# A change to a kernel

A Trainium2 kernel in Tile for eight cores. Each change is traced through the code before it is run; then its result is given, and at the end why.

## The inputs

From the reference program:

~~~python
D_MODEL = 1024
BATCH = 1
SEQ = 1024
DEPTH = 1
N_HEADS = 16
HEAD_DIM = D_MODEL // N_HEADS
D_ATTN = N_HEADS * HEAD_DIM
BLOCK_Q = 128
SB_SCALE = HEAD_DIM ** -0.5
POOL_WINDOWS = (2, 4, 8, 16)
N_POOL_GROUPS = len(POOL_WINDOWS)
D_POOL = D_MODEL
POOL_GROUP_DIM = D_POOL // N_POOL_GROUPS
SPLITS = (D_ATTN, D_ATTN, D_ATTN, D_ATTN, D_POOL, D_POOL, D_MODEL, D_MODEL)
IN_COLS = sum(SPLITS)
EPS = 1e-6
kernel_name = "hybrid_stickbreak_pool_block"
_drawn_inputs = setup_float32
def setup_float32(seed: int = 0) -> dict:
    key = jax.random.key(0)
    ks = jax.random.split(key, 13)
    f32 = jnp.float32
    nrm = lambda k, shape, s: jax.random.normal(k, shape, f32) * s
    return {
        "x": nrm(ks[0], (BATCH, SEQ, D_MODEL), 1.0),
        "c": nrm(ks[1], (BATCH, D_MODEL), 1.0),
        "norm_gain": 1.0 + nrm(ks[2], (DEPTH, D_MODEL), 0.05),
        "w_ada": nrm(ks[3], (DEPTH, D_MODEL, 3 * D_MODEL), 0.5 * D_MODEL ** -0.5),
        "b_ada": nrm(ks[4], (DEPTH, 3 * D_MODEL), 0.01),
        "w_in": nrm(ks[5], (DEPTH, D_MODEL, IN_COLS), D_MODEL ** -0.5),
        "pool_w": nrm(ks[6], (DEPTH, N_POOL_GROUPS, POOL_GROUP_DIM, POOL_GROUP_DIM), POOL_GROUP_DIM ** -0.5),
        "pool_scale": 1.0 + nrm(ks[7], (DEPTH, D_POOL), 0.1),
        "w_branch_a": nrm(ks[8], (DEPTH, D_ATTN, D_MODEL), D_ATTN ** -0.5),
        "w_branch_b": nrm(ks[9], (DEPTH, D_POOL, D_MODEL), D_POOL ** -0.5),
        "w_out": nrm(ks[10], (DEPTH, D_MODEL, D_MODEL), D_MODEL ** -0.5),
        "final_gain": 1.0 + nrm(ks[11], (D_MODEL,), 0.05),
    }
def setup_float32(seed=0):
    import zlib
    import numpy as np
    out = dict(_drawn_inputs(seed))
    spreads = {}
    factors = {'norm_gain': 5.294, 'b_ada': 8.0, 'pool_scale': 5.329}
    for name, (base, spread) in spreads.items():
        noise = np.random.default_rng([zlib.crc32(name.encode()), seed]).standard_normal(out[name].shape)
        drawn = base * np.exp(spread * noise) if base else spread * noise
        out[name] = __import__('jax').numpy.asarray(drawn.astype(out[name].dtype))
    for name, factor in factors.items():
        out[name] = (out[name] * factor).astype(out[name].dtype)
    return out
def setup_inputs():
    return {k: jnp.asarray(v).astype(jnp.bfloat16) for k, v in setup_float32(0).items()}
~~~

## The kernel

This version passes the check below.

~~~python
from contextlib import ExitStack
import ml_dtypes
import numpy as np
from concourse import bass, mybir
from concourse.libnrt import PhysicalAddress, get_dma_mask_from_physical, logical_to_physical_core_id
BF = mybir.dt.bfloat16
F32 = mybir.dt.float32
AL = mybir.AluOpType
AF = mybir.ActivationFunctionType
EPS = 1e-6
ALL = ("core_a", "core_b", "hbm")
def input_shard_spec():
    return {
        "x": (None, ALL, None),
        "w_ada": (None, None, ALL),
        "b_ada": (None, ALL),
        "pool_scale": (None, ALL),
    }
def _bands():
    out = np.zeros((4, 128, 3, 128), np.float32)
    for g, win in enumerate((2, 4, 8, 16)):
        for t in range(128):
            for tp in range(128):
                if t - win < tp <= t:
                    out[g, tp, 0, t] = 1.0 / min(t + 1, win)
                    out[g, tp, 1, t] = 1.0 / win
                if t - win < tp - 128:
                    out[g, tp, 2, t] = 1.0 / win
            out[g, t, 0, t] -= 1.0
            out[g, t, 1, t] -= 1.0
    return out.astype(ml_dtypes.bfloat16)
def _pairsum():
    p = np.arange(128)
    return ((p[:, None] % 32) == (p[None, :] % 32)).astype(np.float32)
def kernel(tc, ins, outs):
    nc = tc.nc
    x, w_in = ins["x"], ins["w_in"]
    out = outs[0]
    sp, act, dve, pe, pool_e = nc.sync, nc.scalar, nc.vector, nc.tensor, nc.gpsimd
    bands_d = nc.inline_tensor(_bands(), name="bands")
    pair_d = nc.inline_tensor(_pairsum(), name="pairs")
    def after(load, producer, why="order of the DMA queue"):
        tc.add_manual_dep(load.ins, producer.ins.name, mybir.DependencyInfo(mybir.DependencyClass.Sync, mybir.DependencyReason.DATA), reason=why)
    with ExitStack() as st:
        cp = st.enter_context(tc.sbuf_pool(name="cp", bufs=1))
        wk = st.enter_context(tc.sbuf_pool(name="wk", bufs=3))
        pa = st.enter_context(tc.psum_pool(name="pa", bufs=2))
        pt = st.enter_context(tc.psum_pool(name="pt", bufs=2))
        st_k = ExitStack()
        pkq = st_k.enter_context(tc.psum_pool(name="pkq", bufs=4))
        modg = cp.tile([128, 8, 3], F32, name="modg")
        hg = [cp.tile([128, 8, 128], BF, name=f"hg{k}") for k in range(8)]
        dT = cp.tile([128, 8, 128], BF, name="dT")
        zb_all = cp.tile([128, 8, 128], BF, name="zb_all")
        sm_all = [cp.tile([128, 8, 128], BF, name=f"sm_all{g}") for g in range(2)]
        ga_all = cp.tile([128, 8, 128], BF, name="ga_all")
        y_all = [cp.tile([128, 8, 256], BF, name=f"y_all{i}") for i in range(4)]
        cst = cp.tile([8, 128], BF, name="cst")
        vst = cp.tile([12, 128], BF, name="vst")
        xo = cp.tile([128, 1024], BF, name="xo")
        wada = cp.tile([128, 8, 384], BF, name="wada")
        W = cp.tile([128, 8, 8, 128], BF, name="W")
        bands = cp.tile([128, 3, 128], BF, name="bands")
        pairs = cp.tile([128, 128], F32, name="pairs")
        w_ba = cp.tile([128, 8, 1024], BF, name="w_ba")
        w_bb = cp.tile([128, 8, 1024], BF, name="w_bb")
        w_o = cp.tile([128, 8, 1024], BF, name="w_o")
        pw = cp.tile([128, 4, 2, 256], BF, name="pw")
        fg = cp.tile([128, 256], BF, name="fg")
        ET = mybir.EngineType
        st2 = ExitStack()
        st2.enter_context(tc.manual_schedule(engines={ET.SP, ET.Activation, ET.DVE, ET.PE, ET.Pool}))
        warm = cp.tile([128, 1], F32, name="warm")
        epst = cp.tile([128, 1], F32, name="epst")
        zt = cp.tile([128, 512], BF, name="zt")
        dve.memset(zt[:], 0.0)
        dve.memset(warm[:], 1.0)
        dve.memset(epst[:], EPS)
        cmask = cp.tile([128, 1024], BF, name="cmask")
        dve.memset(cmask[:, 0:896], 0.0)
        dve.memset(cmask[:, 896:1024], 1.0)
        act.dma_start(out=cst[:], in_=ins["c"][0].rearrange("(a b) -> a b", a=8))
        act.activation(warm[:], warm[:], AF.Sqrt)
        sp.dma_start(out=xo[:], in_=x[0])
        sp.dma_start(out=wada[:], in_=ins["w_ada"][0].rearrange("(k p) c -> p k c", p=128))
        pid = nc.sync.partition_id()
        wv = w_in[0].rearrange("(k p) (g c) -> p k g c", p=128, g=8)
        def load_w(g, k0, nk):
            src = wv[:, k0:k0 + nk, g, bass.ds(pid * 128, 128)]
            return sp.dma_start(out=W[:, k0:k0 + nk, g, :], in_=src)
        kq_loads = [[load_w(1, k, 2), load_w(0, k, 2)] for k in range(0, 8, 2)]
        for g in (2, 3, 4, 5, 7, 6):
            load_w(g, 0, 8)
        sp.dma_start(out=bands[:], in_=bands_d[bass.ds(pid // 2, 1)].rearrange("a p j t -> (a p) j t"))
        sp.dma_start(out=pw[:], in_=ins["pool_w"][0].rearrange("g (k p) d -> p g k d", p=128))
        for wt_, nm in ((w_bb, "w_branch_b"), (w_o, "w_out"), (w_ba, "w_branch_a")):
            src = ins[nm][0].rearrange("(k p) d -> p k d", p=128)
            for i in range(4):
                sp.dma_start(out=wt_[:, 2 * i:2 * i + 2], in_=src[:, 2 * i:2 * i + 2])
        sp.dma_start(out=pairs[:], in_=pair_d[:])
        for c in range(4):
            sp.dma_start(out=fg[c * 32:(c + 1) * 32, :], in_=ins["final_gain"][None, c * 256:(c + 1) * 256].to_broadcast([32, 256]))
        ident = cp.tile([128, 128], BF, name="ident")
        pool_e.memset(ident[:], 0.0)
        pool_e.affine_select(out=ident[:], in_=ident[:], compare_op=AL.not_equal, fill=1.0, base=0, pattern=[[-1, 128]], channel_multiplier=1)
        pool_e.dma_start(out=vst[0:8, :], in_=ins["norm_gain"][0].rearrange("(a b) -> a b", a=8))
        pool_e.dma_start(out=vst[8:11, :], in_=ins["b_ada"][0].rearrange("(a b) -> a b", a=3))
        pool_e.dma_start(out=vst[11:12, :], in_=ins["pool_scale"][:, :])
        pool_e.affine_select(out=cmask[:, 896:1024], in_=cmask[:, 896:1024], compare_op=AL.is_ge, fill=0.0, base=0, pattern=[[1, 128]], channel_multiplier=-1)
        NOM = 6
        oms = [cp.tile([128, 1025], F32, name=f"om{i}") for i in range(NOM)]
        for t in oms:
            pool_e.memset(t[:, 1024:1025], 1.0)
        ones = cp.tile([128, 128], BF, name="ones")
        pool_e.memset(ones[:], 1.0)
        cc = st.enter_context(tc.collective(
            replica_groups=[list(range(8))],
            shared_outs=[modg[:], *[t[:] for t in hg], dT[:], zb_all[:], *[t[:] for t in sm_all], ga_all[:], *[t[:] for t in y_all]],
            sems=23))
        S = list(cc.sems)
        sqj = wk.tile([128, 1024], BF, name="w", bufs=4)
        ssq = cp.tile([128, 2], F32, name="ssq")
        rst = cp.tile([128, 1], F32, name="rst")
        sgc = cp.tile([128, 8], F32, name="sgc")
        sc = cp.tile([128, 8], BF, name="sc")
        cT = cp.tile([128, 8], F32, name="cT")
        vT = cp.tile([128, 12], F32, name="vT")
        pwm = pkq.tile([128, 512], F32, name="k")
        def warm_up(n, w=512):
            for _ in range(n):
                pe.matmul(pwm[:, 0:w], lhsT=zt[:, 0:128], rhs=zt[:, 0:w], start=True, stop=True)
        warm_up(5)
        ptc = pa.tile([128, 8], BF, name="acc")
        pe.transpose(ptc[:], cst[:], ident[0:8, 0:8])
        act.activation(sqj[:, 0:512], xo[:, 0:512], AF.Square, accum_out=ssq[:, 0:1])
        dve.tensor_tensor_reduce(sqj[:, 512:1024], xo[:, 512:1024], xo[:, 512:1024], 1.0 / 1024, EPS, AL.mult, AL.add, ssq[:, 1:2])
        dve.tensor_copy(cT[:], ptc[:])
        act.activation(rst[:], ssq[:, 0:1], AF.Sqrt, scale=1.0 / 1024, bias=ssq[:, 1:2])
        dve.reciprocal(rst[:], rst[:])
        act.activation(sgc[:], cT[:], AF.Sigmoid)
        xn = wk.tile([128, 1024], BF, name="w", bufs=4)
        pxT0 = pt.tile([128, 2, 128], BF, name="wt")
        pxT = pt.tile([128, 6, 128], BF, name="wt")
        for sl in (slice(0, 256), slice(256, 1024)):
            dve.tensor_scalar(xn[:, sl], xo[:, sl], rst[:], None, AL.mult)
        warm_up(3)
        warm_up(2, 128)
        for k in range(8):
            pe.transpose(pxT0[:, k, :] if k < 2 else pxT[:, k - 2, :], xn[:, k * 128:(k + 1) * 128], ident[:])
        hs = [cp.tile([128, 2, 128], BF, name=f"hs{i}") for i in range(4)]
        ev = [None] * 4
        ev[0] = dve.tensor_copy(hs[0][:], pxT0[:])
        dve.tensor_tensor(sc[:], cT[:], sgc[:], AL.mult)
        ev[1] = act.copy(hs[1][:], pxT[:, 0:2, :])
        ev[2] = dve.tensor_copy(hs[2][:], pxT[:, 2:4, :])
        ev[3] = act.copy(hs[3][:], pxT[:, 4:6, :])
        ptv = pa.tile([128, 12], BF, name="acc")
        pe.transpose(ptv[:], vst[:], ident[0:12, 0:12])
        dve.tensor_copy(vT[:], ptv[:])
        pm = pa.tile([128, 3], F32, name="acc")
        for j in range(3):
            for k in range(8):
                pe.matmul(pm[:, j:j + 1], lhsT=wada[:, k, j * 128:(j + 1) * 128], rhs=sc[:, k:k + 1], start=(k == 0), stop=(k == 7))
        mods = cp.tile([128, 3], F32, name="mods")
        emod = dve.tensor_tensor(mods[:], pm[:], vT[:, 8:11], AL.add)
        def send_h(i):
            cc.remote_dma_broadcast_einops(hg[i][:], hs[i // 2][:, i % 2, :], remote_sem=S[13 + i], repeat="R p t -> S p R t")
            cc.wait_inc(S[13 + i], 16, acquire=[hg[i][:]])
        send_h(0)
        cc.remote_dma_broadcast_einops(modg[:], mods[:], remote_sem=S[0], repeat="R p f -> S p R f")
        cc.wait_inc(S[0], 16, acquire=[modg[:]])
        for i in range(1, 8):
            send_h(i)
        for i, e in ((2, emod), (3, emod)):
            for ld in kq_loads[i]:
                after(ld, e)
        mg = modg[:].rearrange("p r i -> p (r i)")
        warm_up(6)
        Am = cp.tile([128, 8], F32, name="Am")
        dve.scalar_tensor_tensor(Am[:], mg[:, 8:16], 1.0, vT[:, 0:8], AL.add, AL.mult)
        def hT(k, r0, n):
            return hg[k][:, r0:r0 + n, :]
        for k in range(8):
            dve.tensor_scalar(hT(k, 0, 8), hT(k, 0, 8), Am[:, k:k + 1], mg[:, k:k + 1], AL.mult, AL.add)
        diag = wk.tile([128, 8, 128], BF, name="wT", bufs=4)
        for k in range(8):
            pool_e.tensor_scalar(diag[:, k, :], ident[:], mg[:, 16 + k:17 + k], None, AL.mult)
        for t in y_all:
            pool_e.memset(t[:].bitcast(F32), 0.0)
        kT = [cp.tile([128, 512], BF, name=f"kT{h}") for h in range(2)]
        qT = [cp.tile([128, 512], BF, name=f"qT{h}") for h in range(2)]
        pkqs = [(p_, pkq.tile([128, 512], F32, name="k"), g, hf) for p_, g, hf in ((kT[0], 1, 0), (kT[1], 1, 1), (qT[1], 0, 1), (qT[0], 0, 0))]
        for k in range(8):
            for _, p_, g, hf in pkqs:
                pe.matmul(p_[:], lhsT=W[:, k, g, :], rhs=hT(k, 4 * hf, 4), start=(k == 0), stop=(k == 7))
        for (d, p_, g, hf), eng in zip(pkqs, (dve.tensor_copy, act.copy, dve.tensor_copy, act.copy)):
            eng(d[:], p_[:])
        st_k.close()
        st_z = ExitStack()
        pz = st_z.enter_context(tc.psum_pool(name="pz", bufs=2))
        vt = [cp.tile([128, 4, 128], BF, name=f"vt{b}") for b in range(2)]
        ut = [cp.tile([128, 4, 128], BF, name=f"ut{b}") for b in range(2)]
        sza = cp.tile([128, 1024], BF, name="sza")
        szb = cp.tile([128, 1024], BF, name="szb")
        sm = [cp.tile([128, 2, 512], BF, name=f"sm{g}") for g in range(2)]
        dTo = cp.tile([128, 1024], BF, name="dTo")
        gate = cp.tile([128, 1024], BF, name="gate")
        def tok_units(g, dst):
            for b0 in range(0, 8, 4):
                p_ = pa.tile([128, 4, 128], F32, name="acc")
                for b in range(b0, b0 + 4):
                    for k in range(8):
                        pe.matmul(p_[:, b - b0, :], lhsT=hT(k, b, 1), rhs=W[:, k, g, :], start=(k == 0), stop=(k == 7))
                    if b == b0 + 1:
                        yield
                act.copy(dst[b0 // 4][:], p_[:])
                yield
        def proj_units(g, finish):
            for hf in range(2):
                p_ = pa.tile([128, 512], F32, name="acc")
                for k in range(8):
                    pe.matmul(p_[:], lhsT=W[:, k, g, :], rhs=hT(k, 4 * hf, 4), start=(k == 0), stop=(k == 7))
                    if k == 3:
                        yield
                finish(p_, hf)
                yield
        def silu_into(dst, scale=None):
            def finish(p_, hf):
                sg = wk.tile([128, 512], F32, name="sg", bufs=2)
                act.activation(sg[:], p_[:], AF.Sigmoid)
                d = dst[:, hf * 512:(hf + 1) * 512]
                if scale is None:
                    dve.tensor_tensor(d, p_[:], sg[:], AL.mult)
                else:
                    dve.scalar_tensor_tensor(d, p_[:], scale, sg[:], AL.mult, AL.mult)
            return finish
        def sig_into(g):
            def finish(p_, hf):
                act.activation(sm[g][:, hf, :], p_[:], AF.Sigmoid)
            return finish
        def pool_units():
            for hf in range(2):
                p_ = pa.tile([128, 512], F32, name="acc")
                for i in range(4):
                    b = 4 * hf + i
                    pe.matmul(p_[:, i * 128:(i + 1) * 128], lhsT=ut[hf][:, i, :], rhs=bands[:, 0 if b == 0 else 1, :], start=True, stop=(b == 0))
                    if b:
                        pe.matmul(p_[:, i * 128:i * 128 + 16], lhsT=ut[(b - 1) // 4][:, (b - 1) % 4, :], rhs=bands[:, 2, 0:16], start=False, stop=True)
                act.copy(dTo[:, hf * 512:(hf + 1) * 512], p_[:])
            yield
        def gate_units():
            for c in range(2):
                pg = pa.tile([128, 512], F32, name="acc")
                for k in range(4):
                    pe.matmul(pg[:, k * 128:(k + 1) * 128], lhsT=ones[:], rhs=diag[:, c * 4 + k, :], start=True, stop=True)
                act.copy(gate[:, c * 512:(c + 1) * 512], pg[:])
            yield
        def a2a(dst, src, sem):
            cc.remote_dma_broadcast_einops(dst[:], src[:].rearrange("p (s t) -> p s t", s=8), remote_sem=sem, rearrange="R p S t -> S p R t")
            cc.wait_inc(sem, 16, acquire=[dst[:]])
        def all_units():
            yield from tok_units(2, vt)
            yield from proj_units(3, silu_into(sza))
            yield from tok_units(4, ut)
            zb = proj_units(5, silu_into(szb, vT[:, 11:12]))
            for _ in range(2):
                yield next(zb)
            yield from pool_units()
            yield from zb
            yield from gate_units()
            yield from proj_units(7, sig_into(1))
            yield from proj_units(6, sig_into(0))
        units = all_units()
        done = [0]
        def fill(n):
            for _ in range(n):
                next(units, None)
                done[0] += 1
        def fill_to(n):
            fill(n - done[0])
        gao = cp.tile([128, 1024], BF, name="gao")
        cnt = [0]
        ws = {}
        wTs = {}
        def front(qb):
            if qb < 0:
                return
            n = (qb + 1) * 128
            zs = [pz.tile([128, 1024], F32, name="z") for _ in range(2)]
            for kb0 in range(0, qb + 1, 4):
                m = min(4, qb + 1 - kb0) * 128
                for h in range(2):
                    hp = slice(h * 64, (h + 1) * 64)
                    pe.matmul(zs[h][:, kb0 * 128:kb0 * 128 + m], lhsT=qT[qb // 4][hp, qb % 4 * 128:(qb % 4 + 1) * 128], rhs=kT[kb0 // 4][hp, 0:m], start=True, stop=True)
            ws[qb] = []
            for h in range(2):
                om = oms[cnt[0] % NOM]
                cnt[0] += 1
                lo = 1024 - n
                act.activation(om[:, lo:1024], zs[h][:, 0:n], AF.Sigmoid, scale=-0.125)
                rv = om[:, lo:1024][:, ::-1]
                dve.tensor_tensor_scan(out=rv, data0=rv, data1=cmask[:, lo:1024][:, ::-1], initial=1.0, op0=AL.mult, op1=AL.max)
                w = wk.tile([128, 1024], BF, name="w", bufs=4)
                pool_e.tensor_tensor(w[:, 0:n], om[:, lo + 1:1025], om[:, lo:1024], AL.subtract)
                ws[qb].append(w)
        def turn(qb):
            wTs[qb] = []
            for h in range(2):
                pw_ = pt.tile([128, 8, 128], BF, name="wt")
                for kb in range(qb + 1):
                    pe.transpose(pw_[:, kb, :], ws[qb][h][:, kb * 128:(kb + 1) * 128], ident[:])
                wT = wk.tile([128, 8, 128], BF, name="wT", bufs=4)
                (act.copy if h == 0 or qb > 3 else dve.tensor_copy)(wT[:, 0:qb + 1, :], pw_[:, 0:qb + 1, :])
                wTs[qb].append(wT)
        def av(qb):
            o = pa.tile([128, 128], F32, name="acc")
            for kb in range(qb + 1):
                for h in range(2):
                    hp = slice(h * 64, (h + 1) * 64)
                    pe.matmul(o[hp, :], lhsT=vt[kb // 4][:, kb % 4, hp], rhs=wTs[qb][h][:, kb, :], start=(kb == 0), stop=(kb == qb))
            dve.tensor_tensor(gao[:, qb * 128:(qb + 1) * 128], o[:], sza[:, qb * 128:(qb + 1) * 128], AL.mult)
        fill(1)
        front(7)
        fill(3)
        front(6)
        fill(4)
        front(5)
        for qb, n1, n2 in ((7, 2, 0), (6, 2, 0), (5, 2, 0), (4, 2, 0), (3, 1, 0), (2, 1, 0), (1, 1, 0), (0, 1, 0)):
            turn(qb)
            fill(n1)
            front(qb - 3)
            av(qb)
            fill(n2)
            if qb == 3:
                a2a(dT, dTo, S[5])
            if qb == 1:
                a2a(zb_all, szb, S[6])
        a2a(ga_all, gao, S[7])
        for k in range(8):
            dve.tensor_tensor(w_o[:, k, :], w_o[:, k, :], gate[:], AL.mult)
        fill_to(22)
        a2a(sm_all[1], sm[1].rearrange("p a b -> p (a b)"), S[8])
        fill(2)
        st_z.close()
        pc = st.enter_context(tc.psum_pool(name="pc", bufs=4))
        gb = [cp.tile([128, 4, 128], BF, name=f"gb{i}") for i in range(2)]
        for i in range(2):
            pmx = pc.tile([128, 4, 128], F32, name="c")
            for m in range(4 * i, 4 * i + 4):
                for kk in range(2):
                    pe.matmul(pmx[:, m - 4 * i, :], lhsT=pw[:, m // 2, kk, (m % 2) * 128:(m % 2 + 1) * 128], rhs=dT[:, (m // 2) * 2 + kk, :], start=(kk == 0), stop=(kk == 1))
            dve.tensor_tensor(gb[i][:], pmx[:], zb_all[:, 4 * i:4 * i + 4], AL.mult)
        fill(20)
        a2a(sm_all[0], sm[0].rearrange("p a b -> p (a b)"), S[12])
        act.activation(warm[:], warm[:], AF.Sqrt)
        parts = [slice(0, 96), slice(96, 128)]
        pbs = [cp.tile([128, 4, 128], F32, name=f"pbs{i}") for i in range(2)]
        mrg = [[cp.tile([128, 4, p_.stop - p_.start], BF, name=f"mrg{h}{i}") for i in range(2)] for h, p_ in enumerate(parts)]
        def branch_b(i):
            ps = pc.tile([128, 4, 128], F32, name="c")
            for m in range(4 * i, 4 * i + 4):
                for k in range(8):
                    pe.matmul(ps[:, m - 4 * i, :], lhsT=w_bb[:, k, m * 128:(m + 1) * 128], rhs=gb[k // 4][:, k % 4, :], start=(k == 0), stop=(k == 7))
            dve.tensor_tensor(pbs[i][:], ps[:], sm_all[1][:, 4 * i:4 * i + 4], AL.mult)
        def branch_a(h, i):
            ts_ = parts[h]
            n = ts_.stop - ts_.start
            ms = slice(4 * i, 4 * i + 4)
            ps = pc.tile([128, 4, n], F32, name="c")
            for m in range(4 * i, 4 * i + 4):
                for k in range(8):
                    pe.matmul(ps[:, m - 4 * i, :], lhsT=w_ba[:, k, m * 128:(m + 1) * 128], rhs=ga_all[:, k, ts_], start=(k == 0), stop=(k == 7))
            mt = wk.tile([128, 4, 96], F32, name="mt", bufs=2)
            dve.tensor_tensor(mt[:, :, 0:n], ps[:], sm_all[0][:, ms, ts_], AL.mult)
            dve.tensor_tensor(mrg[h][i][:], mt[:, :, 0:n], pbs[i][:, :, ts_], AL.add)
        py = {}
        def project(j, ks):
            t0 = 32 * j
            if j not in py:
                py[j] = (pa if j < 2 else pc).tile([128, 256], F32, name="acc" if j < 2 else "c")
                for c in range(4):
                    pe.matmul(py[j][c * 32:(c + 1) * 32, :], lhsT=ident[:, t0:t0 + 32], rhs=xo[:, c * 256:(c + 1) * 256], start=True, stop=False)
            m0 = t0 % 96
            for k in ks:
                for c in range(4):
                    pe.matmul(py[j][c * 32:(c + 1) * 32, :], lhsT=mrg[j // 3][k // 4][:, k % 4, m0:m0 + 32], rhs=w_o[:, k, c * 256:(c + 1) * 256], start=False, stop=(k == 7))
        ysum = [cp.tile([128, 1], F32, name=f"ysum{j}") for j in range(4)]
        def square(j):
            ysq = wk.tile([128, 256], BF, name="ysq", bufs=2)
            act.activation(ysq[:], py[j][:], AF.Square, accum_out=ysum[j][:])
        def finish(j):
            pss = pt.tile([128, 1], F32, name="wt")
            pe.matmul(pss[:], lhsT=pairs[:], rhs=ysum[j][:], start=True, stop=True)
            rs = wk.tile([128, 1], F32, name="rs", bufs=2)
            act.activation(rs[:], pss[:], AF.Sqrt, scale=1.0 / 1024, bias=epst[:])
            dve.reciprocal(rs[:], rs[:])
            dve.scalar_tensor_tensor(y_all[j][:, 0, :], py[j][:], rs[:], fg[:], AL.mult, AL.mult)
        sends = [(0, 0, 128, S[9]), (1, 0, 128, S[10]), (2, 0, 128, S[11]), (3, 0, 64, S[21]), (3, 64, 128, S[22])]
        def gather():
            for arm in tc.SwitchCoreId([ET.Pool]):
                rank = arm.logical % 8
                root = logical_to_physical_core_id(arm.logical - rank, arm.node_id_4)
                to = PhysicalAddress.from_phys(root, node_id=arm.node_id_4)
                assert to.rid == arm.pa.rid
                for j, p0, p1, sem in sends:
                    if rank:
                        cc.remote_dma(y_all[j][p0:p1, rank, :], y_all[j][p0:p1, 0, :], remote_sem=sem, pid=to.pnc, routing_id=to.rid, dma_engine_mask=get_dma_mask_from_physical(arm.pa.phys, root))
                    else:
                        peers = [logical_to_physical_core_id(arm.logical + r, arm.node_id_4) for r in range(1, 8)]
                        cc.wait_inc(sem, sum(get_dma_mask_from_physical(p, root).bit_count() for p in peers), acquire=[y_all[j][p0:p1, 1:8]])
        branch_b(0)
        branch_b(1)
        branch_a(0, 0)
        branch_a(0, 1)
        project(0, range(4))
        branch_a(1, 0)
        project(0, range(4, 8))
        square(0)
        project(1, range(8))
        square(1)
        finish(0)
        branch_a(1, 1)
        finish(1)
        project(2, range(8))
        square(2)
        project(3, range(8))
        finish(2)
        square(3)
        finish(3)
        gather()
        ov = out[0].rearrange("(r t) d -> t r d", t=128)
        for j in range(4):
            for c in range(4):
                sp.dma_start(out=ov[32 * j:32 * j + 32, :, c * 256:(c + 1) * 256], in_=y_all[j][c * 32:(c + 1) * 32])
        st2.close()
~~~

## The check

Each version is built for the chip and then run in the instruction-level simulator with its race detector on. The run must end, and the outputs must be finite and agree with the reference within bounds. A version can fail by a data race, a semaphore race, a deadlock, NaN or inf, wrong values, a read of memory that it has not written, or a refusal by the build. The simulator fills memory that was never written with NaN and refuses most reads of bytes that still belong to an earlier tile. Tile gives a tile its slot at its first write; tiles of one tag take their slots in the order in which the code first writes them, while other ready work may be reordered; a deadlock over slots is found when the kernel is built. The race detector takes semaphore waits and drains, with what follows from them, as order. Queue order serves between TensorE's matmuls and transposes, except in the row-tile case below; on another engine it does not order a compute instruction's write after an earlier compute instruction's read, whatever the distance. It also counts as data races, when nothing orders them, two engines on one PSUM bank and 32-partition quadrant, reads included; two matmuls from different row tiles of one tiling mode into one bank and quadrant; and two Pool instructions in which different Q7 cores both read or both write the same 16 partitions, the cores being counted from each operand's start partition. A wait on an engine's compute instruction covers its earlier compute instructions. Most reads of SBUF or PSUM bytes last written under another tensor's name are refused, padding included.

## Change 1, to the kernel above

~~~diff
--- before.py
+++ after.py
@@ -72,12 +72,12 @@
         st2.enter_context(tc.manual_schedule(engines={ET.SP, ET.Activation, ET.DVE, ET.PE, ET.Pool}))
         warm = cp.tile([128, 1], F32, name="warm")
         epst = cp.tile([128, 1], F32, name="epst")
-        zt = cp.tile([128, 512], BF, name="zt")
-        dve.memset(zt[:], 0.0)
+        cmask = cp.tile([128, 1024], BF, name="cmask")
+        dve.memset(cmask[:, 0:512], 0.0)
+        zt = cmask
         dve.memset(warm[:], 1.0)
         dve.memset(epst[:], EPS)
-        cmask = cp.tile([128, 1024], BF, name="cmask")
-        dve.memset(cmask[:, 0:896], 0.0)
+        dve.memset(cmask[:, 512:896], 0.0)
         dve.memset(cmask[:, 896:1024], 1.0)
         act.dma_start(out=cst[:], in_=ins["c"][0].rearrange("(a b) -> a b", a=8))
         act.activation(warm[:], warm[:], AF.Sqrt)
@@ -118,7 +118,7 @@
             shared_outs=[modg[:], *[t[:] for t in hg], dT[:], zb_all[:], *[t[:] for t in sm_all], ga_all[:], *[t[:] for t in y_all]],
             sems=23))
         S = list(cc.sems)
-        sqj = wk.tile([128, 1024], BF, name="w", bufs=4)
+        sqj = wk.tile([128, 1024], BF, name="w", bufs=6)
         ssq = cp.tile([128, 2], F32, name="ssq")
         rst = cp.tile([128, 1], F32, name="rst")
         sgc = cp.tile([128, 8], F32, name="sgc")
@@ -138,7 +138,7 @@
         act.activation(rst[:], ssq[:, 0:1], AF.Sqrt, scale=1.0 / 1024, bias=ssq[:, 1:2])
         dve.reciprocal(rst[:], rst[:])
         act.activation(sgc[:], cT[:], AF.Sigmoid)
-        xn = wk.tile([128, 1024], BF, name="w", bufs=4)
+        xn = wk.tile([128, 1024], BF, name="w", bufs=6)
         pxT0 = pt.tile([128, 2, 128], BF, name="wt")
         pxT = pt.tile([128, 6, 128], BF, name="wt")
         for sl in (slice(0, 256), slice(256, 1024)):
@@ -175,14 +175,15 @@
             for ld in kq_loads[i]:
                 after(ld, e)
         mg = modg[:].rearrange("p r i -> p (r i)")
-        warm_up(6)
+        warm_up(7)
         Am = cp.tile([128, 8], F32, name="Am")
         dve.scalar_tensor_tensor(Am[:], mg[:, 8:16], 1.0, vT[:, 0:8], AL.add, AL.mult)
         def hT(k, r0, n):
             return hg[k][:, r0:r0 + n, :]
         for k in range(8):
             dve.tensor_scalar(hT(k, 0, 8), hT(k, 0, 8), Am[:, k:k + 1], mg[:, k:k + 1], AL.mult, AL.add)
-        diag = wk.tile([128, 8, 128], BF, name="wT", bufs=4)
+        sm = [cp.tile([128, 2, 512], BF, name=f"sm{g}") for g in range(2)]
+        diag = sm[0][:].rearrange("p a (b c) -> p (a b) c", c=128)
         for k in range(8):
             pool_e.tensor_scalar(diag[:, k, :], ident[:], mg[:, 16 + k:17 + k], None, AL.mult)
         for t in y_all:
@@ -202,59 +203,79 @@
         ut = [cp.tile([128, 4, 128], BF, name=f"ut{b}") for b in range(2)]
         sza = cp.tile([128, 1024], BF, name="sza")
         szb = cp.tile([128, 1024], BF, name="szb")
-        sm = [cp.tile([128, 2, 512], BF, name=f"sm{g}") for g in range(2)]
         dTo = cp.tile([128, 1024], BF, name="dTo")
         gate = cp.tile([128, 1024], BF, name="gate")
+        T = {"pe": 0.0, "act": 1.3, "dve": 1.5, "pool": 0.0}
+        def on(eng, dur, ready=0.0):
+            T[eng] = max(T[eng], ready) + dur
+            return T[eng]
+        acc_free = [0.0, 0.0]
+        def acc_tile(shape):
+            acc_free.sort()
+            T["pe"] = max(T["pe"], acc_free.pop(0))
+            return pa.tile(shape, F32, name="acc")
         def tok_units(g, dst):
             for b0 in range(0, 8, 4):
-                p_ = pa.tile([128, 4, 128], F32, name="acc")
+                p_ = acc_tile([128, 4, 128])
                 for b in range(b0, b0 + 4):
                     for k in range(8):
                         pe.matmul(p_[:, b - b0, :], lhsT=hT(k, b, 1), rhs=W[:, k, g, :], start=(k == 0), stop=(k == 7))
-                    if b == b0 + 1:
+                    if b % 2:
+                        on("pe", 1.08)
+                        if b == b0 + 3:
+                            act.copy(dst[b0 // 4][:], p_[:])
+                            acc_free.append(on("act", 0.5, T["pe"] + 0.15))
                         yield
-                act.copy(dst[b0 // 4][:], p_[:])
-                yield
         def proj_units(g, finish):
             for hf in range(2):
-                p_ = pa.tile([128, 512], F32, name="acc")
+                p_ = acc_tile([128, 512])
                 for k in range(8):
                     pe.matmul(p_[:], lhsT=W[:, k, g, :], rhs=hT(k, 4 * hf, 4), start=(k == 0), stop=(k == 7))
-                    if k == 3:
+                    if k % 4 == 3:
+                        on("pe", 1.08)
+                        if k == 7:
+                            finish(p_, hf)
                         yield
-                finish(p_, hf)
-                yield
         def silu_into(dst, scale=None):
             def finish(p_, hf):
-                sg = wk.tile([128, 512], F32, name="sg", bufs=2)
+                sg = wk.tile([128, 512], BF, name="sg", bufs=2)
+                zc = wk.tile([128, 512], BF, name="zc", bufs=2)
                 act.activation(sg[:], p_[:], AF.Sigmoid)
-                d = dst[:, hf * 512:(hf + 1) * 512]
                 if scale is None:
-                    dve.tensor_tensor(d, p_[:], sg[:], AL.mult)
+                    act.copy(zc[:], p_[:])
                 else:
-                    dve.scalar_tensor_tensor(d, p_[:], scale, sg[:], AL.mult, AL.mult)
+                    act.activation(zc[:], p_[:], AF.Copy, scale=scale)
+                acc_free.append(on("act", 1.0, T["pe"] + 0.15))
+                pump()
+                dve.tensor_tensor(dst[:, hf * 512:(hf + 1) * 512], zc[:], sg[:], AL.mult)
+                on("dve", 0.35, T["act"] + 0.1)
             return finish
         def sig_into(g):
             def finish(p_, hf):
                 act.activation(sm[g][:, hf, :], p_[:], AF.Sigmoid)
+                acc_free.append(on("act", 0.5, T["pe"] + 0.15))
             return finish
         def pool_units():
             for hf in range(2):
-                p_ = pa.tile([128, 512], F32, name="acc")
+                p_ = acc_tile([128, 512])
                 for i in range(4):
                     b = 4 * hf + i
                     pe.matmul(p_[:, i * 128:(i + 1) * 128], lhsT=ut[hf][:, i, :], rhs=bands[:, 0 if b == 0 else 1, :], start=True, stop=(b == 0))
                     if b:
                         pe.matmul(p_[:, i * 128:i * 128 + 16], lhsT=ut[(b - 1) // 4][:, (b - 1) % 4, :], rhs=bands[:, 2, 0:16], start=False, stop=True)
+                on("pe", 0.4)
                 act.copy(dTo[:, hf * 512:(hf + 1) * 512], p_[:])
-            yield
+                acc_free.append(on("act", 0.5, T["pe"] + 0.15))
+                yield
         def gate_units():
             for c in range(2):
-                pg = pa.tile([128, 512], F32, name="acc")
+                pg = acc_tile([128, 512])
                 for k in range(4):
                     pe.matmul(pg[:, k * 128:(k + 1) * 128], lhsT=ones[:], rhs=diag[:, c * 4 + k, :], start=True, stop=True)
+                on("pe", 0.3)
                 act.copy(gate[:, c * 512:(c + 1) * 512], pg[:])
-            yield
+                acc_free.append(on("act", 0.5, T["pe"] + 0.15))
+                yield
         def a2a(dst, src, sem):
             cc.remote_dma_broadcast_einops(dst[:], src[:].rearrange("p (s t) -> p s t", s=8), remote_sem=sem, rearrange="R p S t -> S p R t")
             cc.wait_inc(sem, 16, acquire=[dst[:]])
@@ -265,80 +286,119 @@
             zb = proj_units(5, silu_into(szb, vT[:, 11:12]))
             for _ in range(2):
                 yield next(zb)
-            yield from pool_units()
-            yield from zb
+            pool = pool_units()
+            yield next(pool)
+            yield next(zb)
+            yield next(pool)
+            yield next(zb)
             yield from gate_units()
             yield from proj_units(7, sig_into(1))
             yield from proj_units(6, sig_into(0))
         units = all_units()
+        n_units = 4 * 6 + 2 + 2
         done = [0]
+        dT_at, zb_at, mb_at = 15, 17, 23
         def fill(n):
             for _ in range(n):
-                next(units, None)
+                next(units)
                 done[0] += 1
-        def fill_to(n):
-            fill(n - done[0])
         gao = cp.tile([128, 1024], BF, name="gao")
-        cnt = [0]
-        ws = {}
-        wTs = {}
+        order = [7, 6, 5, 4, 3, 2, 1, 0]
+        scans, ws, wTs = [], {}, {}
+        z_free, sub_done, wT_done, turned = [0.0, 0.0], {}, {}, set()
         def front(qb):
-            if qb < 0:
-                return
             n = (qb + 1) * 128
+            T["pe"] = max([T["pe"], *z_free])
             zs = [pz.tile([128, 1024], F32, name="z") for _ in range(2)]
             for kb0 in range(0, qb + 1, 4):
                 m = min(4, qb + 1 - kb0) * 128
                 for h in range(2):
                     hp = slice(h * 64, (h + 1) * 64)
                     pe.matmul(zs[h][:, kb0 * 128:kb0 * 128 + m], lhsT=qT[qb // 4][hp, qb % 4 * 128:(qb % 4 + 1) * 128], rhs=kT[kb0 // 4][hp, 0:m], start=True, stop=True)
-            ws[qb] = []
+            on("pe", 0.11 + n * 0.00052)
             for h in range(2):
-                om = oms[cnt[0] % NOM]
-                cnt[0] += 1
+                om = oms[(order.index(qb) * 2 + h) % NOM]
                 lo = 1024 - n
                 act.activation(om[:, lo:1024], zs[h][:, 0:n], AF.Sigmoid, scale=-0.125)
-                rv = om[:, lo:1024][:, ::-1]
-                dve.tensor_tensor_scan(out=rv, data0=rv, data1=cmask[:, lo:1024][:, ::-1], initial=1.0, op0=AL.mult, op1=AL.max)
-                w = wk.tile([128, 1024], BF, name="w", bufs=4)
-                pool_e.tensor_tensor(w[:, 0:n], om[:, lo + 1:1025], om[:, lo:1024], AL.subtract)
-                ws[qb].append(w)
+                z_free[h] = on("act", 0.06 + n * 0.00084, T["pe"] + 0.15)
+                scans.append((qb, h, om, lo, T["act"] + 0.1))
+            ws[qb] = []
+        def scan():
+            qb, h, om, lo, ready = scans.pop(0)
+            n = 1024 - lo
+            rv = om[:, lo:1024][:, ::-1]
+            dve.tensor_tensor_scan(out=rv, data0=rv, data1=cmask[:, lo:1024][:, ::-1], initial=1.0, op0=AL.mult, op1=AL.max)
+            on("dve", 0.06 + n * 0.00208, ready)
+            w = wk.tile([128, 1024], BF, name="w", bufs=6)
+            pool_e.tensor_tensor(w[:, 0:n], om[:, lo + 1:1025], om[:, lo:1024], AL.subtract)
+            sub_done[qb, h] = on("pool", 0.06 + n * 0.00219, T["dve"] + 0.15)
+            ws[qb].append(w)
+        def room(qb):
+            return len([1 for q, h in sub_done if h == 1 and q not in turned]) < 3 or qb in [q for q, h in sub_done]
+        def pump():
+            while scans and room(scans[0][0]) and max(T["dve"], scans[0][4]) <= T["pe"]:
+                scan()
         def turn(qb):
             wTs[qb] = []
             for h in range(2):
                 pw_ = pt.tile([128, 8, 128], BF, name="wt")
                 for kb in range(qb + 1):
                     pe.transpose(pw_[:, kb, :], ws[qb][h][:, kb * 128:(kb + 1) * 128], ident[:])
+                on("pe", (qb + 1) * 0.068)
                 wT = wk.tile([128, 8, 128], BF, name="wT", bufs=4)
-                (act.copy if h == 0 or qb > 3 else dve.tensor_copy)(wT[:, 0:qb + 1, :], pw_[:, 0:qb + 1, :])
+                n = (qb + 1) * 128
+                if T["dve"] + 0.5 < T["act"] and not scans:
+                    dve.tensor_copy(wT[:, 0:qb + 1, :], pw_[:, 0:qb + 1, :])
+                    wT_done[qb] = max(wT_done.get(qb, 0), on("dve", 0.06 + n * 0.0006, T["pe"] + 0.15))
+                else:
+                    act.copy(wT[:, 0:qb + 1, :], pw_[:, 0:qb + 1, :])
+                    wT_done[qb] = max(wT_done.get(qb, 0), on("act", 0.06 + n * 0.00084, T["pe"] + 0.15))
                 wTs[qb].append(wT)
+            turned.add(qb)
         def av(qb):
-            o = pa.tile([128, 128], F32, name="acc")
+            o = acc_tile([128, 128])
             for kb in range(qb + 1):
                 for h in range(2):
                     hp = slice(h * 64, (h + 1) * 64)
                     pe.matmul(o[hp, :], lhsT=vt[kb // 4][:, kb % 4, hp], rhs=wTs[qb][h][:, kb, :], start=(kb == 0), stop=(kb == qb))
+            on("pe", 0.1 + (qb + 1) * 0.068)
+            pump()
             dve.tensor_tensor(gao[:, qb * 128:(qb + 1) * 128], o[:], sza[:, qb * 128:(qb + 1) * 128], AL.mult)
+            acc_free.append(on("dve", 0.25, T["pe"] + 0.15))
+        sent = set()
+        def send_ready(force=False):
+            for at, dst, src, sem in ((dT_at, dT, dTo, S[5]), (zb_at, zb_all, szb, S[6])):
+                if sem not in sent and (done[0] >= at + 2 or force):
+                    sent.add(sem)
+                    a2a(dst, src, sem)
         fill(1)
         front(7)
-        fill(3)
-        front(6)
-        fill(4)
-        front(5)
-        for qb, n1, n2 in ((7, 2, 0), (6, 2, 0), (5, 2, 0), (4, 2, 0), (3, 1, 0), (2, 1, 0), (1, 1, 0), (0, 1, 0)):
-            turn(qb)
-            fill(n1)
-            front(qb - 3)
-            av(qb)
-            fill(n2)
-            if qb == 3:
-                a2a(dT, dTo, S[5])
-            if qb == 1:
-                a2a(zb_all, szb, S[6])
+        fronts, turns, avs = order[1:], list(order), []
+        while turns or avs:
+            pump()
+            send_ready()
+            now = T["pe"]
+            if avs and wT_done[avs[0]] + 0.1 <= now:
+                av(avs.pop(0))
+            elif turns and sub_done.get((turns[0], 1), 1e9) + 0.1 <= now and len(avs) < 2:
+                turn(turns[0])
+                avs.append(turns.pop(0))
+            elif fronts and max(z_free) <= now and (len(order) - len(fronts) < 3 or (order[len(order) - len(fronts) - 3], 1) in sub_done):
+                front(fronts.pop(0))
+            elif done[0] < n_units - 4:
+                fill(1)
+            else:
+                later = [wT_done[avs[0]] + 0.1] if avs else []
+                if turns and len(avs) < 2:
+                    if (turns[0], 1) not in sub_done:
+                        scan()
+                    later.append(sub_done.get((turns[0], 1), now) + 0.1)
+                T["pe"] = max(now, min(later)) + 0.01
+        send_ready(True)
         a2a(ga_all, gao, S[7])
         for k in range(8):
             dve.tensor_tensor(w_o[:, k, :], w_o[:, k, :], gate[:], AL.mult)
-        fill_to(22)
+        fill(n_units - 4 - done[0])
         a2a(sm_all[1], sm[1].rearrange("p a b -> p (a b)"), S[8])
         fill(2)
         st_z.close()
@@ -350,7 +410,7 @@
                 for kk in range(2):
                     pe.matmul(pmx[:, m - 4 * i, :], lhsT=pw[:, m // 2, kk, (m % 2) * 128:(m % 2 + 1) * 128], rhs=dT[:, (m // 2) * 2 + kk, :], start=(kk == 0), stop=(kk == 1))
             dve.tensor_tensor(gb[i][:], pmx[:], zb_all[:, 4 * i:4 * i + 4], AL.mult)
-        fill(20)
+        fill(2)
         a2a(sm_all[0], sm[0].rearrange("p a b -> p (a b)"), S[12])
         act.activation(warm[:], warm[:], AF.Sqrt)
         parts = [slice(0, 96), slice(96, 128)]
@@ -423,8 +483,9 @@
         finish(1)
         project(2, range(8))
         square(2)
-        project(3, range(8))
+        project(3, range(4))
         finish(2)
+        project(3, range(4, 8))
         square(3)
         finish(3)
         gather()
~~~

### Trace

1. Hunks.
- `zt` becomes `cmask`, whose memset is split at column 512.
- Tag `w` goes from 4 to 6 slots.
- `warm_up(7)`; `diag` becomes a view of `sm[0]` and leaves tag `wT`.
- A build-time clock `T` and `acc_free` steer emission; tag `acc` keeps 2 slots.
- `silu_into` uses bf16 `sg` and `zc`, both written by ScalarE.
- `pool_units` and `gate_units` yield twice; pooling interleaves with `zb`.
- A `while` loop picks `front`, `scan`, `turn`, `av`, `fill`; `send_ready` sends on `S[5]`, `S[6]`.
- Closing fills are recounted; `project(3)` is split around `finish(2)`.

2. Aliases. `warm_up` reads `zt[:, 0:512]`, written by `dve.memset(cmask[:, 0:512], 0.0)` under that name. `diag` covers all 1024 columns of `sm[0]`; Pool writes it, `gate_units` reads it, and `sig_into(0)` overwrites it later in program order, a write after read on one tile that Tile tracks. Closed.

3. SBUF bytes per partition, small tiles rounded to 32. First `cp` block, `modg` to `fg`: 123232. `warm`, `epst`, `cmask`, `ident`, `oms` (6×4128), `ones`: 27392. Statistics, `hs`, `mods`, `Am`: 2336. `sm` to `gao`: 22528. `gb`, `pbs`, `mrg`, `ysum`: 8320. `wk`: 12288+8192+2048+2048+3072+1024+64 = 28736. Total 212544. The Trainium skill, "SBUF — State Buffer", gives about 208 KiB usable, 212992 bytes. It fits by only a few hundred bytes.

4. New operands. `activation(zc, p_, AF.Copy, scale=vT[:, 11:12])` reads PSUM on ScalarE with an fp32 per-partition scale and writes SBUF. Both readers of `p_` are ScalarE, so no two reading engines meet on that bank. The DVE multiply has two SBUF inputs from partition 0.

5. Unit numbering: `vt` 1–4, `sza` 5–8, `ut` 9–12, `zb` 13–14, pool half 0 at 15, `zb` 16, pool half 1 at 17, `zb` 18, `gate` 19–20, `sm[1]` 21–24, `sm[0]` 25–28. This matches `n_units = 28`. `szb[:, 512:1024]` is written only in unit 18. After the loop come `send_ready(True)` and the `w_o` multiply by `gate[:]`, both before `fill(n_units - 4 - done[0])`. Does the loop end with `done` at 18 and at 20 or more? Only the clock decides, so it is run by hand (value is `T["pe"]` afterwards; "7a" is scan qb 7, h 0, with its Pool finish).

6. First part.
- unit 1 1.08; front7 1.72 (`z_free` 3.71); unit 2 2.80; unit 3 3.88; 7a 7.54; front6 4.46.
- unit 4 5.54; 7b 9.84; unit 5 6.62; front5 7.13; unit 6 8.21, 6a 11.86.
- unit 7 9.29; front4 9.73; unit 8 10.81, 6b 14.23.
- turn7 11.90 (`wT_done` 13.92); front3 12.27; unit 9 13.35; 5a 16.07; unit 10 14.43; 5b 17.82; av7 15.08.

The first `av` follows unit 8, so `vt` and `sza` are written before it reads them.

7. Middle.
- turn6 16.03 (17.33); front2 16.34; 4a 19.28; unit 11 17.42. av6 needs 17.43, a near tie; unit 12 18.50.
- 4b 20.74; av6 19.08, 3a 21.92; turn5 19.89 (21.04); front1 20.14; unit 13 21.22.
- 3b 23.10; av5 21.72, 2a 24.00; turn4 22.40 (23.41); front0 22.58.

All fronts are emitted with `done` at 13.

8. End.
- 2b 24.90; unit 14 23.66, 1a 25.52; av4 24.10; turn3 24.65 (25.79).
- unit 15 25.21; turn2 25.62 (27.06); 1b 26.87; av3 needs 25.89, so unit 16 26.70, which leaves one `acc` tile open.
- 0a 27.21, 0b 27.55; av3 27.07; turn1 27.34 (27.91); av2 27.77; turn0 27.91 (28.33).
- av1 needs 28.01, so unit 17 28.57; `send_ready` sees `17 >= 15 + 2` and sends `dTo`, both halves written.
- av1 29.46; av0 follows at once, since 28.43 has passed. `turns` and `avs` are empty.

The loop ends with `done[0] == 17`.

9. Consequence. `send_ready(True)` takes the `force` arm and emits `a2a(zb_all, szb, S[6])`, reading all 1024 columns of `szb`. Columns 512–1023 have no earlier writer; unit 18 is emitted afterwards and is ordered behind this read. Then `dve.tensor_tensor(w_o[:, k, :], w_o[:, k, :], gate[:], AL.mult)` reads `gate`, whose first write is unit 19. Can the tie of step 7 rescue this? It exchanges av6 and unit 12; the serial DVE and Pool scan chain still ends near 27.5, and TensorE time before that is shared between the same work. One more unit could cover `szb`, but three more, about 1.7 plus ScalarE waits, do not fit, so `gate` stays unwritten. The earlier code had run its gate unit (18 in the old numbering) inside the loop at qb 2.

10. Slots. `om`: `front` at index i requires `(order[i-3], 1) in sub_done`, so the previous user's subtract is already emitted. `w`: `room` allows three unturned blocks, six tiles, in 6 slots. `wT`: `len(avs) < 2` bounds it to four tiles. `acc`: at most one unit is open while `av` or a pool half takes the other slot, and each of those is freed by a read emitted right after it; `acc_free` is never empty at a pop. The `else` arm with the bare `scan()` is not reached, since `done` stays below 24. No slot cycle appears.

11. Tail. `fill(7)` reaches 24 before `sm[1]` is sent; two `fill(2)` reach 28 before `sm[0]` is sent; `next(units)` never overruns. Between the halves of `project(3)`, the `start=True` matmul of `finish(2)` writes `pss` in pool `pt`, another bank, so the written-bits of `py[3]` survive.

12. Weighing. The emission order is fixed at build time, so the early reads occur on every schedule: first the unwritten half of `szb`, then the whole of `gate`. How the builder treats a tile read before its first write is not printed, which leaves some chance of a refusal, as does the narrow SBUF margin; NaN in `w_o` is what would follow if the reads went through. The forecast is a failure by a read of memory never written.

Verdict before the run: it reads memory that it has not written, or goes out of bounds (chance of passing: 5 in 100).

### Result

The version read memory that it had not written, or went out of bounds.

~~~text
concourse.bass_interp.WorkerFailure: Worker process crashed during simulation: 1 (exit code 1), 2 (exit code 1), 3 (exit code 1), 4 (exit code 1), 5 (exit code 1), 6 (exit code 1), 7 (exit code 1), 8 (exit code 1)
Worker 1 raised RuntimeError: Attempt to read data for sbuf tensor szb_394 (id: 72) accessed memory that's uninitialized
(The other workers' errors are in this exception's `raised`, and on stderr.)
~~~

## Trying a fix

Steps 8 and 9 found it: szb in the message is the source of the S[6] send, emitted with done[0] at 17, before unit 18. A repair must emit units 18 to 20 ahead of that send, which also covers gate, step 9's second unwritten read.

~~~diff
--- before.py
+++ after.py
@@ -395,4 +395,5 @@
                     later.append(sub_done.get((turns[0], 1), now) + 0.1)
                 T["pe"] = max(now, min(later)) + 0.01
+        fill(n_units - 8 - done[0])
         send_ready(True)
         a2a(ga_all, gao, S[7])
~~~

The added fill reaches 20 units before the forced send and the w_o multiply, so szb and gate are both written first; the later fill then emits only units 21 to 24, still 28 in all. TensorE keeps its instruction order, because neither the sends nor the multiply use it, so the slots that the build accepted should stand. The remaining risk is a fault hidden so far, such as a race or bf16 rounding in sg and zc. Chance of passing: 88 in 100.

The patched version passed the check.

The run confirms that 20 units before the forced send suffice; the patched version was not run on a chip. The patch cures the fault and keeps the change. The cause's "must emit units 18 to 20 ahead of that send" is too strong: unit 18 must precede the send, units 19 and 20 only the `w_o` multiply. The patch gives up emitting the `ga_all` send before these units. The loop condition could require 20 units instead.

## Why change 1 failed

A read is ordered only behind writes emitted before it, and a version can fail by a read of bytes never written; the check states the second half. The original kernel's fixed `fill` counts finished `zb` before its send at `qb == 1`. The `force` arm has no test of `done[0]`, while the unforced arm waits for 19 units before it sends `szb`.

A chip would be harmed (not run): the code would send stale SBUF bytes into the `zb_all` of ranks 4 to 7, the receivers of columns 512 to 1023, which feeds `gb` and the output.

The trace in hindsight. Steps 5, 8 and 9 decided it. The printed message confirms that the loop ended before unit 18; the exact count of 17 stays the trace's. The result settles both doubts of step 12: the build accepted a read emitted before its first write, and SBUF space sufficed. Step 3's margin rested on assumed padding and an approximate limit. The early read of `gate` is not reported in the printed message; the patched version does not have it.

To carry over. When a fixed emission order is replaced by a build-time clock or heuristic, number the generator's yields, find the unit that last writes each buffer, and check that every forced send or read after the loop comes behind that unit on every path, by a `fill` or by the loop's condition.
